# A change to a kernel

A Trainium2 kernel in Tile. Each change is traced through the code before it is run; then its result is given, and at the end why.

## The inputs

From the reference program:

~~~python
D_MODEL = 2048
BATCH = 1
SEQ = 512
DEPTH = 1
D_MIX = D_MODEL
HG_DK = 128
HG_DV = 128
HG_WIDTH = D_MIX // 2
HG_HEADS = HG_WIDTH // HG_DV
HG_QK = HG_HEADS * HG_DK
GDN_DK = 128
GDN_DV = 128
GDN_WIDTH = D_MIX - HG_WIDTH
GDN_HEADS = GDN_WIDTH // GDN_DV
GDN_QK = GDN_HEADS * GDN_DK
CONV_K = 4
CHUNK = 64
D_FF = 4 * D_MODEL
N_MOD = 6
EPS = 1e-6
HG_COLS = 2 * HG_QK + 2 * HG_WIDTH
GDN_CONV_CH = 2 * GDN_QK + GDN_WIDTH
GDN_COLS = GDN_CONV_CH + GDN_WIDTH + 2 * GDN_HEADS
IN_COLS = HG_COLS + GDN_COLS
kernel_name = "hybrid_hgrn2_gdn_parallel_heads_adaln"
_drawn_inputs = setup_inputs
def setup_inputs(seed: int = 0) -> dict:
    key = jax.random.key(seed)
    ks = jax.random.split(key, 20)
    f32 = jnp.float32
    nrm = lambda k, s, sc: jax.random.normal(k, s, f32) * sc
    gain = lambda k, s: 1.0 + 0.05 * jax.random.normal(k, s, f32)
    dtv = jnp.exp(jax.random.uniform(ks[13], (DEPTH, GDN_HEADS), f32, np.log(1e-3), np.log(1e-1)))
    return {
        "x": nrm(ks[0], (BATCH, SEQ, D_MODEL), 1.0),
        "c": nrm(ks[1], (BATCH, D_MODEL), 1.0),
        "w_ada": nrm(ks[2], (DEPTH, D_MODEL, N_MOD * D_MODEL), 0.5 * D_MODEL ** -0.5),
        "b_ada": nrm(ks[3], (DEPTH, N_MOD * D_MODEL), 0.02),
        "pre_mix_norm": gain(ks[4], (DEPTH, D_MODEL)),
        "post_mix_norm": gain(ks[5], (DEPTH, D_MODEL)),
        "pre_ffn_norm": gain(ks[6], (DEPTH, D_MODEL)),
        "post_ffn_norm": gain(ks[7], (DEPTH, D_MODEL)),
        "w_in": nrm(ks[8], (DEPTH, D_MODEL, IN_COLS), D_MODEL ** -0.5),
        "hg_lb_logits": nrm(ks[9], (DEPTH + 1, HG_HEADS, HG_DK), 0.5),
        "hg_norm": gain(ks[10], (DEPTH, HG_DV)),
        "gdn_conv_w": nrm(ks[11], (DEPTH, CONV_K, GDN_CONV_CH), CONV_K ** -0.5),
        "gdn_a_log": jnp.log(jax.random.uniform(ks[12], (DEPTH, GDN_HEADS), f32, 1.0, 16.0)),
        "gdn_dt_bias": dtv + jnp.log(-jnp.expm1(-dtv)),
        "gdn_norm": gain(ks[14], (DEPTH, GDN_DV)),
        "w_out": nrm(ks[15], (DEPTH, D_MIX, D_MODEL), D_MIX ** -0.5),
        "w_ff1": nrm(ks[16], (DEPTH, D_MODEL, D_FF), D_MODEL ** -0.5),
        "w_ff2": nrm(ks[17], (DEPTH, D_FF, D_MODEL), D_FF ** -0.5),
    }
def setup_inputs(seed=0):
    import zlib
    import numpy as np
    out = dict(_drawn_inputs(seed))
    spreads = {}
    factors = {'post_mix_norm': 3.543,
     'pre_ffn_norm': 3.63,
     'post_ffn_norm': 3.941,
     'hg_norm': 4.553,
     'gdn_norm': 5.726}
    for name, (base, spread) in spreads.items():
        noise = np.random.default_rng([zlib.crc32(name.encode()), seed]).standard_normal(out[name].shape)
        drawn = base * np.exp(spread * noise) if base else spread * noise
        out[name] = __import__('jax').numpy.asarray(drawn.astype(out[name].dtype))
    for name, factor in factors.items():
        out[name] = (out[name] * factor).astype(out[name].dtype)
    return out
~~~

## The kernel

This version passes the check below. Parts that the changes do not touch are left out, as marked.

~~~python
from contextlib import ExitStack
import concourse.bass as bass
import concourse.tile as tile
from concourse import mybir
from concourse._compat import with_exitstack
from concourse.masks import make_identity
F32 = mybir.dt.float32
F32R = mybir.dt.float32r
I16 = mybir.dt.int16
BF16 = mybir.dt.bfloat16
AF = mybir.ActivationFunctionType
ALU = mybir.AluOpType
# ... lines 13 to 18 stand in the diff
NCH = T // P
NH = 8
# ... lines 21 to 23 left out
C_HQ, C_HF, C_HI, C_HG = 0, 1024, 2048, 3072
C_GQ, C_GK, C_GV, C_GG, C_AB = 4096, 5120, 6144, 7168, 8192
class WeightStream:
    def __init__(self, nc, pool, plan, load_ahead, split_ahead, bufs):
        self.nc, self.pool, self.plan = nc, pool, plan
        self.la, self.sa, self.bufs = load_ahead, split_ahead, bufs
        self.on_get = None
        self.alt = None
        self.nl = self.ns = self.ng = 0
        self.raw, self.hl = {}, {}
    def _load(self):
        i = self.nl
        raw = self.pool.tile([P, 1024], F32, tag="raw", name=f"raw{i}", bufs=self.bufs[0])
# ... lines 37 to 42 left out
        self.raw[i] = raw
# ... lines 44 to 46 left out
        raw = self.raw.pop(i)
        pool, nb = self.pool, self.bufs
        if len(self.plan[i]) > 2:
            pool, nb = self.alt, (0, self.plan[i][2], self.plan[i][2])
        h = pool.tile([P, 1024], F32R, tag="wh", name=f"wh{i}", bufs=nb[1])
        lo = pool.tile([P, 1024], F32R, tag="wl", name=f"wl{i}", bufs=nb[2])
        self.nc.scalar.copy(out=h, in_=raw)
# ... lines 54 to 61 left out
    def get(self, key):
        i = self.ng
        assert self.plan[i][0] == key, (self.plan[i][0], key)
        n = len(self.plan)
        while self.nl < min(n, i + 1 + self.la):
            self._load()
            while self.ns < min(self.nl, i + 1 + self.sa):
                self._split()
        while self.ns < min(n, i + 1 + self.sa):
            self._split()
        self.ng += 1
        if self.on_get is not None:
            self.on_get()
        return self.hl.pop(i)
# ... lines 76 to 83 left out
):
    nc = tc.nc
    PSUM = bass.MemoryType.PSUM
    xf = x[0]
    outf = out[0]
    Wi, Wo, W1, W2 = w_in[0], w_out[0], w_ff1[0], w_ff2[0]
    Wa = w_ada[0].rearrange("(p r) n -> p r n", p=P)
    const = ctx.enter_context(tc.tile_pool(name="const", bufs=1))
    big = ctx.enter_context(tc.tile_pool(name="big", bufs=1))
    wpool = ctx.enter_context(tc.tile_pool(name="wpool", bufs=2))
# ... lines 94 to 101 left out
    def wrow(W, r, nb):
        return W[r : r + 256, nb * 512 : (nb + 1) * 512].rearrange("(k p) n -> p k n", p=P)
    start_groups = [("g", 0, C_GQ), ("g", 0, C_GV), ("h", 0, C_HQ), ("h", 0, C_HI), ("g", 1, C_GQ), ("g", 1, C_GV)]
    NB_FF = DFF // P
    RB = 4
    NR = NB_FF // RB
    plan = []
    for q in range(4):
        for g in start_groups:
            plan.append((("in", g, q), wpair(Wi, g[2] + g[1] * P, q)))
    def plan_in1(col):
# ... lines 113 to 138 stand in the diff
                plan.append((("f1", r * RB * P + g * 256, q), w256(W1, r * RB * P + g * 256, q)))
    def plan_f2(r):
        for nb in range(4):
            for hf in range(RB // 2):
                plan.append((("f2", r, nb, hf), wrow(W2, r * RB * P + hf * 256, nb)))
    for r in range(NR):
        plan_f1(r)
# ... lines 146 to 151 stand in the diff
    ones = const.tile([P, P], F32, name="ones")
    nc.gpsimd.memset(ones, 1.0)
    mhalf = const.tile([P, 16], F32, name="mhalf")
    nc.gpsimd.memset(mhalf, -0.5)
    triu = const.tile([P, P], F32, name="triu")
# ... lines 157 to 163 left out
    blk16 = const.tile([P, P], F32, name="blk16")
# ... lines 165 to 185 left out
    hH = big.tile([P, KT, T], F32R, tag="hH", name="hH")
    hL = big.tile([P, KT, T], F32R, tag="hL", name="hL")
# ... lines 188 to 198 left out
    nwh = const.tile([P, 2], F32, name="nwh")
    la = const.tile([P, NCH, NH], F32, name="la")
# ... lines 201 to 221 left out
    def ada_pool(a, ncol, r0, nr, acc, first):
        dst = acc if first else a
        for r in range(nr):
            s = slice(r * ncol, (r + 1) * ncol)
            nc.scalar.activation(out=dst[:, s], in_=a[:, s], func=AF.Copy, scale=c2[:, r0 + r : r0 + r + 1])
# ... lines 227 to 235 stand in the diff
                                identity=ident)
        ht = pool(kt)
        nc.scalar.activation(out=ht, in_=ps, func=AF.Identity, scale=scv[:, kt : kt + 1],
# ... lines 239 to 242 left out
    part_pool = partst.enter_context(tc.tile_pool(name="part", bufs=1))
    mixAst = ExitStack()
    mixA = mixAst.enter_context(tc.tile_pool(name="mixA", bufs=1))
    mixst = ExitStack()
    MIXA = ("up", "z", "th", "kT", "qT", "vT", "gate", "KS", "QP", "hf", "qs", "hv", "hgate")
    pools = {}
    def mt(tag, name, bufs=1, shape=(P, T), dt=F32):
        pool = mixA if tag in MIXA else pools["mix"]
        return pool.tile(list(shape), dt, tag=tag, name=name, bufs=bufs)
    heads = {}
    def conv_silu(u, blk, tag, name, bufs):
        up = mt("up", f"up{name}", 1, (P, T + 3))
        nc.gpsimd.memset(up[:, :3], 0.0)
        nc.scalar.copy(out=up[:, 3:], in_=u)
# ... lines 257 to 273 left out
    def gpre(kind, h, u):
        d = heads.setdefault(("g", h), {})
        if kind == C_GK:
            d["k"] = conv_silu(u, 8 + h, "kT", f"kT{h}", 2)
        elif kind == C_GQ:
            d["q"] = conv_silu(u, h, "qT", f"qT{h}", 1)
        elif kind == C_GV:
            d["v"] = conv_silu(u, 16 + h, "vT", f"vT{h}", 1)
        else:
            d["g"] = gate_of(u, f"ggate{h}", "gate")
    def hpre(kind, h, u):
        d = heads.setdefault(("h", h), {})
        if kind == C_HF:
            th = mt("th", f"hth{h}")
            nc.scalar.activation(out=th, in_=u, func=AF.Tanh, scale=0.5)
            d["KS"] = mt("KS", f"KS{h}")
            d["f"] = mt("hf", f"f{h}")
            nc.vector.tensor_scalar(out=d["f"], in0=th, scalar1=hga[:, h : h + 1], scalar2=hgb[:, h : h + 1],
                                    op0=ALU.mult, op1=ALU.add)
            nc.vector.tensor_scalar(out=d["KS"], in0=th, scalar1=hgan[:, h : h + 1], scalar2=hgb1[:, h : h + 1],
                                    op0=ALU.mult, op1=ALU.add)
        elif kind == C_HQ:
            d["qs"] = mt("qs", f"qs{h}")
            nc.scalar.copy(out=d["qs"], in_=u)
            d["QP"] = mt("QP", f"QP{h}")
            nc.vector.tensor_tensor(out=d["QP"], in0=u, in1=d["f"], op=ALU.mult)
        elif kind == C_HI:
            d["v"] = mt("hv", f"hvT{h}")
            nc.scalar.copy(out=d["v"], in_=u)
        else:
            d["g"] = gate_of(u, f"hgate{h}", "hgate")
    partial = {}
# ... lines 306 to 315 stand in the diff
        for tok in range(4):
            nc.sync.dma_start(out=xn4[:, tok, :], in_=xf[tok * P : (tok + 1) * P, :])
        vec = mt("U", "vec", 1, (114, P))
# ... lines 319 to 338 left out
        pv = sm("pv")
        nc.tensor.transpose(out=pv[:, :114], in_=vec, identity=ident[:114, :114])
        nc.scalar.copy(out=vecT, in_=pv[:, :114])
        pv = sm("pv2")
        nc.tensor.transpose(out=pv[:, :96], in_=cvr, identity=ident[:96, :96])
        nc.scalar.copy(out=convT, in_=pv[:, :96])
# ... lines 345 to 365 left out
        junk = sp.tile([P, 1024], BF16, name="junkx")
        for tok in range(4):
# ... lines 368 to 374 left out
        def blocks(g):
            return [(g[0], g[1], g[2]), (g[0], g[1], g[2] + 1024)]
# ... lines 377 to 386 stand in the diff
            nc.vector.tensor_tensor(out=abw[:, :, 16:32], in0=abraw, in1=abw[:, :, 0:16].bitcast(F32),
                                    op=ALU.subtract)
            pab = sm("pab")
# ... lines 390 to 425 left out
        for q in range(4):
# ... lines 427 to 429 left out
            for kp in range(2 * q, 2 * q + 2):
# ... lines 431 to 451 left out
                nc.vector.tensor_tensor(out=shm[:, ks], in0=pc[:, 2:4], in1=b_shm[:, ks], op=ALU.add)
                for kt in (2 * kp, 2 * kp + 1):
# ... lines 454 to 491 stand in the diff
    def bm(m, n=P):
# ... lines 493 to 506 stand in the diff
            rsqrt_to(rs, sso, 1.0 / P, EPS)
        else:
            nc.vector.tensor_tensor(out=rs, in0=sso, in1=rq, op=ALU.mult)
            nc.vector.tensor_tensor(out=rs, in0=rs, in1=rq, op=ALU.mult)
# ... lines 511 to 526 stand in the diff
    def gdn_rec(h):
        d = heads[("g", h)]
        kT, qT, vT = d["k"], d["q"], d["v"]
        hs = slice(h, h + 1)
        egh, ekh, tlh, bh = (t[:, :, h] for t in (eg, ekt, tl, beta))
        junk = mt("junk", f"junk{h}", 1, (P, P), BF16)
# ... lines 533 to 546 stand in the diff
        rsqrt_to(rr.rearrange("p a c -> p (a c)"), ss.rearrange("p a c -> p (a c)"), 1.0, 4 * EPS)
        rk, rq = rr[:, 0, :], rr[:, 1, :]
        sc = mt("gsc", f"gsc{h}", 1, (P, 4, NCH))
        rb, rho, nre, rqs = (sc[:, i, :] for i in range(4))
        nc.vector.tensor_tensor(out=rho, in0=rk, in1=bh, op=ALU.mult)
        nc.vector.tensor_scalar(out=rb, in0=rho, scalar1=0.5, scalar2=None, op0=ALU.mult)
# ... lines 553 to 563 stand in the diff
            nc.scalar.activation(out=qd[:, ch, :], in_=E[:, ch, :], func=AF.Exp, bias=gcum[:, ch, hs])
        nc.gpsimd.tensor_tensor(out=qd, in0=qd, in1=c3(qT), op=ALU.mult)
        nc.scalar.activation(out=E, in_=E, func=AF.Abs)
        nc.scalar.activation(out=E, in_=E, func=AF.Exp, scale=-1.0)
        Ap = mt("Ap", f"Ap{h}", 1, (P, NCH, P))
        at = mt("at", f"at{h}", 1, (P, NCH, P))
        rs = mt("Tm", f"rsm{h}", 1, (P, NCH, P))
        nc.gpsimd.tensor_tensor(out=rs, in0=bm(stril), in1=bc(rho), op=ALU.mult)
# ... lines 572 to 586 stand in the diff
        nc.vector.tensor_reduce(out=ad, in_=ya.rearrange("p c (b j) -> p c j b", b=8),
                                axis=mybir.AxisListType.X, op=ALU.add)
# ... lines 589 to 598 stand in the diff
        nc.vector.tensor_copy(out=uc, in_=bm(im16, 16))
# ... lines 600 to 605 left out
        U = mt("U", f"U{h}", 1, (P, NCH, P))
        nc.vector.tensor_tensor(
            out=U.rearrange("p c (b j) -> p c b j", b=8),
# ... lines 609 to 634 stand in the diff
        for ch in range(NCH):
            cs = slice(ch * P, (ch + 1) * P)
            if ch == 0:
# ... lines 638 to 671 stand in the diff
        at = mt("hat", f"hat{h}", 1, (P, NCH, P))
# ... lines 673 to 680 stand in the diff
            nb = T // (2 * b)
# ... lines 682 to 688 stand in the diff
            k4 = KS.rearrange("p (n two b) -> p n two b", two=2, b=b)
            nc.vector.tensor_tensor(out=q4[:, :, 1, :], in0=q4[:, :, 1, :],
                                    in1=tv[:, :, 0:1].broadcast_to([P, nb, b]), op=ALU.mult)
            nc.vector.tensor_tensor(out=k4[:, :, 0, :], in0=k4[:, :, 0, :],
                                    in1=tv[:, :, 1:2].broadcast_to([P, nb, b]), op=ALU.mult)
# ... lines 694 to 735 stand in the diff
    def ada_chunks():
        for seg in (4, 3, 2):
            for cb in range(4):
# ... lines 739 to 742 left out
        tiles = {}
        accs_ = {}
        for i, (seg, cb, r) in enumerate(todo):
# ... lines 746 to 769 left out
    steps = ada_rest()
    pace = {"on": False, "n": 0, "done": 0}
    total = sum(1 for e in plan if e[0][0] == "in1") - 12
    def on_get():
        if not pace["on"]:
            return
        pace["n"] += 1
        while pace["done"] * total < pace["n"] * 192:
# ... lines 778 to 835 stand in the diff
            xr.append(mp.tile([P, D], F32, tag=f"xr{tok}", name=f"xr{tok}"))
            nc.sync.dma_start(out=xr[tok], in_=xf[tok * P : (tok + 1) * P, :])
        ssy = mp.tile([P, 4, 4], F32, name="ssy")
        ssm = mp.tile([P, 2, 4], F32, name="ssm")
# ... lines 840 to 850 stand in the diff
            if nb < 3:
                return
            nc.vector.tensor_reduce(out=ssm[:, 0, tok : tok + 1], in_=ssy[:, tok, :],
                                    axis=mybir.AxisListType.X, op=ALU.add)
            rsqrt_to(rsm[:, 0, tok : tok + 1], ssm[:, 0, tok : tok + 1], 1.0 / D, EPS)
            for hf in range(2):
                cs = slice(hf * 1024, (hf + 1) * 1024)
                nc.vector.scalar_tensor_tensor(out=xr[tok][:, cs], in0=z[:, tok, cs], scalar=rsm[:, 0, tok : tok + 1],
                                               in1=xr[tok][:, cs], op0=ALU.mult, op1=ALU.add)
                nc.scalar.activation(out=junk, in_=xr[tok][:, cs], func=AF.Square,
                                     accum_out=ssy[:, tok, hf : hf + 1])
            nc.vector.tensor_tensor(out=ssm[:, 1, tok : tok + 1], in0=ssy[:, tok, 0:1], in1=ssy[:, tok, 1:2],
                                    op=ALU.add)
# ... lines 864 to 875 stand in the diff
                for tok in range(4):
                    out_mm(ps4[tok], w, r, tok, i == 0, i == 7)
            wl_ = [ws.get(("out", r, nb)) for r in OUT_PAIRS[n:]]
            for tok in range(4):
                for i, r in enumerate(OUT_PAIRS[n:]):
# ... lines 881 to 887 stand in the diff
            if kt == 0:
                h2H = big.tile([P, KT, T], F32R, tag="hH", name="h2H")
                h2L = big.tile([P, KT, T], F32R, tag="hL", name="h2L")
# ... lines 891 to 894 left out
            nc.vector.scalar_tensor_tensor(out=h2L[:, kt, :], in0=ht, scalar=shf[:, kt : kt + 1],
                                           in1=h2H[:, kt, :].bitcast(F32), op0=ALU.add, op1=ALU.subtract)
# ... lines 897 to 903 stand in the diff
        def ada_gtf():
# ... lines 905 to 910 left out
        def ff1(r):
            gH[r] = fp.tile([P, RB, T], F32R, tag="gH", name=f"gH{r}", bufs=2)
            gL[r] = fp.tile([P, RB, T], F32R, tag="gL", name=f"gL{r}", bufs=2)
            for g in range(RB // 2):
                col = r * RB * P + g * 256
                pss_ = [pj(f"pf{col}_{cb}") for cb in range(2)]
                for q in range(4):
                    wH, wL = ws.get(("f1", col, q))
                    for cb in range(2):
                        for kk in range(4):
                            kt = q * 4 + kk
                            cs = slice(cb * P, (cb + 1) * P)
                            mm3(pss_[cb], wH[:, kk, cs], wL[:, kk, cs], h2H[:, kt, :], h2L[:, kt, :],
                                kt == 0, kt == KT - 1)
                for cb in range(2):
# ... lines 926 to 930 left out
                    nc.scalar.copy(out=gH[r][:, j, :], in_=sq)
                    nc.vector.tensor_tensor(out=gL[r][:, j, :], in0=sq, in1=gH[r][:, j, :].bitcast(F32),
# ... lines 933 to 939 stand in the diff
                        ts = slice(tok * P, (tok + 1) * P)
# ... lines 941 to 952 left out
        steps = ada_gtf()
# ... lines 954 to 959 left out
        Gf = big.tile([P, D], F32, tag="hL", name="Gf")
        nc.sync.dma_start(out=Gf, in_=post_ffn_norm[0].partition_broadcast(P))
        for cb in range(4):
# ... lines 963 to 966 left out
        xr = big.tile([P, 4, D], F32, tag="hH", name="x2r")
        for tok in range(4):
# ... lines 969 to 972 left out
        junk = fp.tile([P, 512], BF16, name="junkf")
# ... lines 974 to 992 left out
def kernel(**inputs):
# ... lines 994 to 1000 left out
    for name in _INS:
        a = _np.ascontiguousarray(inputs[name])
        arrays[f"in_{name}_dram"] = a
        args.append(nc.dram_tensor(f"in_{name}_dram", a.shape, _mybir.dt.from_np(a.dtype), kind="ExternalInput").ap())
    for i, (shape, dtype) in enumerate(_OUTS):
        dt = _mybir.dt.from_np(_np.dtype(dtype))
        args.append(nc.dram_tensor(f"out_{i}_dram", shape, dt, kind="ExternalOutput").ap())
# ... lines 1008 to 1012 left out
~~~

## The check

Each version is built for the chip and then run in the instruction-level simulator with its race detector on. The run must end, and the outputs must be finite and agree with the reference within bounds. A version can fail by a data race, a semaphore race, a deadlock, NaN or inf, wrong values, a read of memory that it has not written, or a refusal by the build. The simulator fills memory that was never written with NaN and refuses most reads of bytes that still belong to an earlier tile. Tile gives a tile its slot at its first write; tiles of one tag take their slots in the order in which the code first writes them, while other ready work may be reordered; a deadlock over slots is found when the kernel is built. The race detector takes semaphore waits and drains, with what follows from them, as order. Queue order serves between TensorE's matmuls and transposes, except in the row-tile case below; on another engine it does not order a compute instruction's write after an earlier compute instruction's read, whatever the distance. It also counts as data races, when nothing orders them, two engines on one PSUM bank and 32-partition quadrant, reads included; two matmuls from different row tiles of one tiling mode into one bank and quadrant; and two Pool instructions in which different Q7 cores both read or both write the same 16 partitions, the cores being counted from each operand's start partition. A wait on an engine's compute instruction covers its earlier compute instructions. Most reads of SBUF or PSUM bytes last written under another tensor's name are refused, padding included.

## Change 1, to the kernel above

~~~diff
--- before.py
+++ after.py
@@ -13,6 +13,7 @@
 P = 128
 NADA = 4
 NLAST = 3
+SLACK = 1.0
 T = 512
 D = 2048
 KT = D // P
@@ -113,26 +114,19 @@
         for hf in range(2):
             plan.append((("in1", col, hf), w128(Wi, col, hf)))
     OUT_PAIRS = [8, 0, 10, 2, 12, 4, 14, 6]
-    def plan_out():
-        for nb in range(4):
-            for i, r in enumerate(OUT_PAIRS):
-                e = (("out", r, nb), wrow(Wo, r * P, nb))
-                plan.append(e + (NLAST,) if nb == 3 and i >= 8 - NLAST else e)
-    units = []
-    for h in range(NH):
-        units += [("gpre", h), ("grec", h), ("hpre", h), ("hrec", h), ("gfin", h), ("hfin", h)]
-    for kind, h in units:
-        if kind == "gpre" and h >= 2:
+    for h in range(1, NH):
+        if h >= 2:
             for cc in (C_GK, C_GQ, C_GV):
                 plan_in1(cc + h * P)
-        elif kind == "gfin" and h >= 2:
+        for cc in (C_HF, C_HQ, C_HI):
+            plan_in1(cc + h * P)
+        if h >= 2:
             plan_in1(C_GG + h * P)
-        elif kind == "hpre" and h >= 1:
-            for cc in (C_HF, C_HQ, C_HI):
-                plan_in1(cc + h * P)
-        elif kind == "hfin" and h >= 1:
-            plan_in1(C_HG + h * P)
-    plan_out()
+        plan_in1(C_HG + h * P)
+    for nb in (0, 0, 1, 2, 3):
+        for i, r in enumerate(OUT_PAIRS):
+            e = (("out", r, nb), wrow(Wo, r * P, nb))
+            plan.append(e + (NLAST,) if nb == 3 and i >= 8 - NLAST else e)
     def plan_f1(r):
         for g in range(RB // 2):
             for q in range(4):
@@ -146,6 +140,19 @@
         if r >= 1:
             plan_f2(r - 1)
     plan_f2(NR - 1)
+    psx = ctx.enter_context(tc.tile_pool(name="psx", bufs=1, space=PSUM))
+    def bank(tag, name):
+        return psx.tile([P, T], F32, tag=tag, name=name, bufs={"pj": 3, "wg": 2}.get(tag, 1))
+    clock = [0.0]
+    def mm(ps, lhsT, rhs, start=True, stop=True):
+        nc.tensor.matmul(ps, lhsT=lhsT, rhs=rhs, start=start, stop=stop)
+        n = 1
+        for k in rhs.shape[1:]:
+            n *= k
+        clock[0] += max(n, 256) / 512 * 0.2135 if rhs.dtype == F32R else max(n, 128) / 512 * 0.87
+    def tp(ps, in_):
+        nc.tensor.transpose(out=ps, in_=in_, identity=ident)
+        clock[0] += 0.107
     ws = WeightStream(nc, wpool, plan, 3, 1, (3, 2, 2))
     ident = const.tile([P, P], F32, name="ident")
     make_identity(nc, ident)
@@ -227,9 +234,9 @@
         if not first:
             nc.gpsimd.tensor_tensor(out=acc, in0=a, in1=acc, op=ALU.add)
     def mm3(ps, aH, aL, bH, bL, start, stop):
-        nc.tensor.matmul(ps, lhsT=aH, rhs=bH, start=start, stop=False)
-        nc.tensor.matmul(ps, lhsT=aH, rhs=bL, start=False, stop=False)
-        nc.tensor.matmul(ps, lhsT=aL, rhs=bH, start=False, stop=stop)
+        mm(ps, aH, bH, start, False)
+        mm(ps, aH, bL, False, False)
+        mm(ps, aL, bH, False, stop)
     def modulate(pool, ps, kt, xn, scv, shv):
         for tok in range(4):
             nc.tensor.transpose(out=ps[:, tok * P : (tok + 1) * P], in_=xn[tok][:, kt * P : (kt + 1) * P],
@@ -306,10 +313,10 @@
     with ExitStack() as st:
         sp = st.enter_context(tc.tile_pool(name="start", bufs=1))
         pools["mix"] = sp
-        psa = st.enter_context(tc.tile_pool(name="psa", bufs=1, space=PSUM))
-        pss = st.enter_context(tc.tile_pool(name="pss", bufs=2, space=PSUM))
+        sm_n = [0]
         def sm(name):
-            return pss.tile([P, T], F32, tag="sm", name=name)
+            sm_n[0] += 1
+            return bank(("sg", "sh")[sm_n[0] % 2], name)
         craw = sp.tile([P, KT], F32, name="craw")
         nc.sync.dma_start(out=craw, in_=c[0].rearrange("(p r) -> p r", p=P))
         xn4 = big.tile([P, 4, D], F32, tag="y", name="xn4")
@@ -377,10 +384,27 @@
         accs = {}
         for g in start_groups[:3]:
             for b in blocks(g):
-                accs[b] = psa.tile([P, T], F32, tag=f"acc{b[0]}{b[1]}_{b[2]}", name=f"acc{b[0]}{b[1]}_{b[2]}")
+                accs[b] = bank(("pj", "pj", "pj", "wg", "wg", "wh")[len(accs)], f"acc{b[0]}{b[1]}_{b[2]}")
         for g in start_groups[3:]:
             for b in blocks(g):
                 partial[b] = part_pool.tile([P, T], F32, tag="part", bufs=6, name=f"part{b[0]}{b[1]}_{b[2]}")
+        def start_group(gi, q, done=None):
+            wH, wL = ws.get(("in", start_groups[gi], q))
+            for cb, b in enumerate(blocks(start_groups[gi])):
+                ps = accs[b] if gi < 3 else sm(f"pp{b[0]}{b[1]}_{b[2]}_{q}")
+                for kk in range(4):
+                    kt = q * 4 + kk
+                    wi = cb * 4 + kk
+                    first = kk == 0 and (q == 0 or gi >= 3)
+                    last = kk == 3 and (q == 3 or gi >= 3)
+                    mm3(ps, wH[:, wi, :], wL[:, wi, :], hH[:, kt, :], hL[:, kt, :], first, last)
+                    yield 0
+                if gi >= 3:
+                    pt = partial[b]
+                    if q == 0:
+                        nc.scalar.copy(out=pt, in_=ps)
+                    else:
+                        nc.vector.tensor_tensor(out=pt, in0=ps, in1=pt, op=ALU.add)
         def decay_terms():
             abw = mt("kt", "abw", 1, (P, KT, 32), F32R)
             nc.vector.tensor_copy(out=abw[:, :, 0:16], in_=abraw)
@@ -454,38 +478,21 @@
                     modulate(lambda kt: mt("ht", f"ht{kt}", 2), sm(f"pt{kt}"), kt, xn, sc1, shm)
             if q == 3:
                 decay_terms()
-            for gi, g in enumerate(start_groups):
-                wH, wL = ws.get(("in", g, q))
-                for cb in range(2):
-                    b = blocks(g)[cb]
-                    ps = accs[b] if gi < 3 else sm(f"pp{b[0]}{b[1]}_{b[2]}_{q}")
-                    for kk in range(4):
-                        kt = q * 4 + kk
-                        wi = cb * 4 + kk
-                        first = kk == 0 and (q == 0 or gi >= 3)
-                        last = kk == 3 and (q == 3 or gi >= 3)
-                        mm3(ps, wH[:, wi, :], wL[:, wi, :], hH[:, kt, :], hL[:, kt, :], first, last)
-                    if gi >= 3:
-                        pt = partial[b]
-                        if q == 0:
-                            nc.scalar.copy(out=pt, in_=ps)
-                        else:
-                            nc.vector.tensor_tensor(out=pt, in0=ps, in1=pt, op=ALU.add)
-        for kind in (C_GK, C_GQ, C_GV, C_GG):
-            gpre(kind, 0, accs[("g", 0, kind)])
-        for kind in (C_HF, C_HQ):
-            hpre(kind, 0, accs[("h", 0, kind)])
+                continue
+            for gi in range(len(start_groups)):
+                for _ in start_group(gi, q):
+                    pass
     pools["mix"] = mixst.enter_context(tc.tile_pool(name="mix", bufs=1))
     psj = ctx.enter_context(tc.tile_pool(name="psj", bufs=3, space=PSUM))
-    psmx = mixst.enter_context(tc.tile_pool(name="psmx", bufs=1, space=PSUM))
     def pj(name):
-        return psj.tile([P, T], F32, tag="pj", name=name)
-    def pw(name, tag="wg", bufs=2):
-        return psmx.tile([P, NCH, P], F32, tag=tag, name=name, bufs=bufs)
+        return bank("pj", name)
+    def pw(name, tag="wg"):
+        return bank(tag, name).rearrange("p (c n) -> p c n", c=NCH)
     def pwh(name):
-        return pw(name, "wh", 1)
+        return pw(name, "wh")
     def pq(name, tag="sg"):
-        return psmx.tile([P, P], F32, tag=tag, name=name, bufs=1)
+        return bank(tag, name)[:, :P]
+    tokens = set()
     oT = big.tile([P, 16, T], F32, tag="y", name="oT")
     def bc(v, n=P):
         return v.unsqueeze(2).broadcast_to([P, NCH, n])
@@ -493,14 +500,15 @@
         return m.unsqueeze(1).broadcast_to([P, NCH, n])
     def c3(t):
         return t.rearrange("p (c n) -> p c n", c=NCH)
-    def project(col):
+    def project(col, out):
         ps = pj(f"pj{col}")
         for hf in range(2):
             wH, wL = ws.get(("in1", col, hf))
             for kk in range(8):
                 kt = hf * 8 + kk
                 mm3(ps, wH[:, kk, :], wL[:, kk, :], hH[:, kt, :], hL[:, kt, :], kt == 0, kt == KT - 1)
-        return ps
+                yield 0
+        out.append(ps)
     def finish_head(name, slot, osb, sso, nw, gate, rq=None):
         rs = mt("rs", f"rs{name}", 1, (P, NCH))
         if rq is None:
@@ -511,16 +519,16 @@
             rsqrt_to(rs, rs, 1.0 / P, EPS)
             nc.vector.tensor_tensor(out=rs, in0=rs, in1=rq, op=ALU.mult)
         nc.vector.tensor_tensor(out=osb, in0=osb, in1=bc(rs), op=ALU.mult)
+        yield 5.0
         po = pw(f"po{name}") if name[0] == "g" else pwh(f"po{name}")
         for ch in range(NCH):
-            nc.tensor.transpose(out=po[:, ch, :], in_=osb[:, ch, :], identity=ident)
+            tp(po[:, ch, :], osb[:, ch, :])
         nc.vector.scalar_tensor_tensor(out=oT[:, slot, :], in0=po.rearrange("p c n -> p (c n)"), scalar=nw, in1=gate,
                                        op0=ALU.mult, op1=ALU.mult)
     def gdn_decay(h):
         pg = pw(f"pg{h}")
         for ch in range(NCH):
-            nc.tensor.matmul(pg[:, ch, :], lhsT=la[:, ch, h : h + 1].broadcast_to([P, P]), rhs=triu,
-                             start=True, stop=True)
+            mm(pg[:, ch, :], la[:, ch, h : h + 1].broadcast_to([P, P]), triu)
         E = mt("E", f"E{h}", 1, (P, NCH, P))
         nc.vector.tensor_tensor(out=E, in0=pg, in1=bc(gcum[:, :, h]), op=ALU.subtract)
         heads.setdefault(("g", h), {})["E"] = E
@@ -533,14 +541,14 @@
         ss = mt("ss", f"ss{h}", 1, (P, 2, NCH))
         pk = pw(f"pk{h}")
         for ch in range(NCH):
-            nc.tensor.transpose(out=pk[:, ch, :], in_=kT[:, ch * P : (ch + 1) * P], identity=ident)
+            tp(pk[:, ch, :], kT[:, ch * P : (ch + 1) * P])
         for ch in range(NCH):
             nc.scalar.activation(out=junk, in_=pk[:, ch, :], func=AF.Square, accum_out=ss[:, 0, ch : ch + 1])
         kt = mt("kt", f"kt{h}", 1, (P, NCH, P))
         nc.vector.tensor_tensor(out=kt, in0=pk, in1=bc(ekh), op=ALU.mult)
         pqq = pw(f"pqq{h}")
         for ch in range(NCH):
-            nc.tensor.transpose(out=pqq[:, ch, :], in_=qT[:, ch * P : (ch + 1) * P], identity=ident)
+            tp(pqq[:, ch, :], qT[:, ch * P : (ch + 1) * P])
         for ch in range(NCH):
             nc.scalar.activation(out=junk, in_=pqq[:, ch, :], func=AF.Square, accum_out=ss[:, 1, ch : ch + 1])
         rr = mt("rr", f"rr{h}", 1, (P, 2, NCH))
@@ -553,11 +561,14 @@
         nc.vector.tensor_tensor(out=rho, in0=rho, in1=rk, op=ALU.mult)
         nc.vector.scalar_tensor_tensor(out=nre, in0=rho, scalar=-1.0, in1=egh, op0=ALU.mult, op1=ALU.mult)
         nc.vector.tensor_scalar(out=rqs, in0=rq, scalar1=P ** -0.5, scalar2=None, op0=ALU.mult)
+        yield 3.5
         pv = pw(f"pvv{h}")
         for ch in range(NCH):
-            nc.tensor.transpose(out=pv[:, ch, :], in_=vT[:, ch * P : (ch + 1) * P], identity=ident)
+            tp(pv[:, ch, :], vT[:, ch * P : (ch + 1) * P])
         vb = mt("vb", f"vb{h}", 1, (P, NCH, P))
         nc.vector.tensor_tensor(out=vb, in0=pv, in1=bc(rb), op=ALU.mult)
+        tokens.add(("v", h))
+        yield 2.0
         E = d["E"]
         qd = mt("qd", f"qd{h}", 1, (P, NCH, P))
         for ch in range(NCH):
@@ -572,15 +583,17 @@
         pkk = pw(f"pkk{h}")
         for ch in range(NCH):
             cs = slice(ch * P, (ch + 1) * P)
-            nc.tensor.matmul(pkk[:, ch, :], lhsT=kT[:, cs], rhs=kT[:, cs], start=True, stop=True)
+            mm(pkk[:, ch, :], kT[:, cs], kT[:, cs])
         nc.vector.tensor_tensor(out=Ap, in0=pkk, in1=E, op=ALU.mult)
         nc.vector.tensor_tensor(out=Ap, in0=Ap, in1=rs, op=ALU.mult)
+        yield 1.0
         pqk = pw(f"pqk{h}")
         for ch in range(NCH):
             cs = slice(ch * P, (ch + 1) * P)
-            nc.tensor.matmul(pqk[:, ch, :], lhsT=kT[:, cs], rhs=qT[:, cs], start=True, stop=True)
+            mm(pqk[:, ch, :], kT[:, cs], qT[:, cs])
         nc.vector.tensor_tensor(out=at, in0=pqk, in1=E, op=ALU.mult)
         nc.gpsimd.tensor_tensor(out=at, in0=at, in1=bm(triu), op=ALU.mult)
+        tokens.add(("q", h))
         ya = mt("ya", f"yad{h}", 1, (P, NCH, P))
         nc.vector.tensor_tensor(out=ya, in0=Ap, in1=bm(blk16), op=ALU.mult)
         ad = mt("ad", f"ad{h}", 1, (P, NCH, 16))
@@ -589,10 +602,11 @@
         X = mt("X", f"X{h}", 1, (P, NCH, 16, 16))
         nc.vector.tensor_tensor(out=X, in0=ad.unsqueeze(2).broadcast_to([P, NCH, 16, 16]),
                                 in1=im16.unsqueeze(1).unsqueeze(3).broadcast_to([P, NCH, 16, 16]), op=ALU.mult)
+        yield 6.0
         for half in range(2):
             xs = X[:, 2 * half : 2 * half + 2].rearrange("p c i j -> p (c i j)")
             pb = pw(f"pb{h}_{half}").rearrange("p c n -> p (c n)")
-            nc.tensor.matmul(pb, lhsT=blk16, rhs=xs, start=True, stop=True)
+            mm(pb, blk16, xs)
             nc.scalar.copy(out=xs, in_=pb)
         uc = mt("uc", f"uc{h}", 1, (P, NCH, 16))
         tmp = mt("utmp", f"utmp{h}", 1, (P, NCH, 16))
@@ -609,26 +623,30 @@
             in0=uc.unsqueeze(2).broadcast_to([P, NCH, 8, 16]),
             in1=blk16.rearrange("p (b j) -> p b j", b=8).unsqueeze(1).broadcast_to([P, NCH, 8, 16]),
             op=ALU.mult)
+        yield 9.0
         Tm = mt("Tm", f"Tm{h}", 1, (P, NCH, P))
         ptt = pw(f"ptt{h}")
         for ch in range(NCH):
-            nc.tensor.transpose(out=ptt[:, ch, :], in_=U[:, ch, :], identity=ident)
+            tp(ptt[:, ch, :], U[:, ch, :])
         nc.scalar.copy(out=Tm, in_=ptt)
+        yield 0.5
         for l in (4, 5, 6):
             py = pw(f"py{h}_{l}")
             for ch in range(NCH):
-                nc.tensor.matmul(py[:, ch, :], lhsT=Ap[:, ch, :], rhs=U[:, ch, :], start=True, stop=True)
+                mm(py[:, ch, :], Ap[:, ch, :], U[:, ch, :])
             Y = mt("ya", f"Y{h}_{l}", 1, (P, NCH, P))
             nc.vector.tensor_tensor(out=Y, in0=py, in1=bm(lmask[l]), op=ALU.mult)
+            yield 2.2
             pz = pw(f"pz{h}_{l}")
             for ch in range(NCH):
-                nc.tensor.matmul(pz[:, ch, :], lhsT=Tm[:, ch, :], rhs=Y[:, ch, :], start=True, stop=True)
+                mm(pz[:, ch, :], Tm[:, ch, :], Y[:, ch, :])
             nc.vector.tensor_tensor(out=U, in0=U, in1=pz, op=ALU.subtract)
             if l < 6:
                 pzt = pw(f"pzt{h}_{l}")
                 for ch in range(NCH):
-                    nc.tensor.matmul(pzt[:, ch, :], lhsT=Y[:, ch, :], rhs=Tm[:, ch, :], start=True, stop=True)
+                    mm(pzt[:, ch, :], Y[:, ch, :], Tm[:, ch, :])
                 nc.vector.tensor_tensor(out=Tm, in0=Tm, in1=pzt, op=ALU.subtract)
+            yield 2.8
         osb = mt("ya", f"osb{h}", 1, (P, NCH, P))
         sso = mt("sso", f"sso{h}", 1, (P, NCH))
         S = None
@@ -638,34 +656,41 @@
                 R = vb[:, 0, :]
             else:
                 p1 = pq(f"p1_{h}_{ch}")
-                nc.tensor.matmul(p1, lhsT=kT[:, cs], rhs=S, start=True, stop=True)
+                mm(p1, kT[:, cs], S)
                 R = mt("R", f"R{h}_{ch}", 2, (P, P))
                 nc.vector.scalar_tensor_tensor(out=R, in0=p1, scalar=nre[:, ch : ch + 1], in1=vb[:, ch, :],
                                                op0=ALU.mult, op1=ALU.add)
+                yield 1.5
             p2 = pq(f"p2_{h}_{ch}")
-            nc.tensor.matmul(p2, lhsT=U[:, ch, :], rhs=R, start=True, stop=True)
+            mm(p2, U[:, ch, :], R)
             vn = mt("vn", f"vn{h}_{ch}", 2, (P, P))
             nc.scalar.copy(out=vn, in_=p2)
-            po = pw(f"po{h}_{ch}")[:, 0, :]
-            if ch > 0:
-                nc.tensor.matmul(po, lhsT=qd[:, ch, :], rhs=S, start=True, stop=False)
-            nc.tensor.matmul(po, lhsT=at[:, ch, :], rhs=vn, start=ch == 0, stop=True)
+            yield 1.5
             if ch < NCH - 1:
                 p4 = pq(f"p4_{h}_{ch}")
-                nc.tensor.matmul(p4, lhsT=kt[:, ch, :], rhs=vn, start=True, stop=True)
+                mm(p4, kt[:, ch, :], vn)
                 Sn = mt("S", f"S{h}_{ch}", 2, (P, P))
                 if ch == 0:
                     nc.vector.tensor_copy(out=Sn, in_=p4)
                 else:
                     nc.vector.scalar_tensor_tensor(out=Sn, in0=S, scalar=tlh[:, ch : ch + 1], in1=p4,
                                                    op0=ALU.mult, op1=ALU.add)
+            po = pw(f"po{h}_{ch}")[:, 0, :]
+            if ch > 0:
+                mm(po, qd[:, ch, :], S, True, False)
+            mm(po, at[:, ch, :], vn, ch == 0, True)
+            if ch < NCH - 1:
                 S = Sn
             nc.vector.tensor_copy(out=osb[:, ch, :], in_=po)
             nc.scalar.activation(out=junk, in_=osb[:, ch, :], func=AF.Square, accum_out=sso[:, ch : ch + 1])
+            yield 1.0
+        tokens.add(("grec", h))
         d.update(osb=osb, sso=sso, rqs=rqs)
     def gdn_fin(h):
+        yield "gate_g", h
         d = heads.pop(("g", h))
-        finish_head(f"g{h}", 8 + h, d["osb"], d["sso"], nwh[:, 1:2], d["g"], d["rqs"])
+        yield from finish_head(f"g{h}", 8 + h, d["osb"], d["sso"], nwh[:, 1:2], d["g"], d["rqs"])
+        tokens.add(("gfin", h))
     def hg_rec(h):
         d = heads[("h", h)]
         f, KS, qs, QP, vT = (d[k] for k in ("f", "KS", "qs", "QP", "v"))
@@ -673,8 +698,9 @@
         pd = pwh(f"pd{h}")
         for ch in range(NCH):
             cs = slice(ch * P, (ch + 1) * P)
-            nc.tensor.matmul(pd[:, ch, :], lhsT=KS[:, cs], rhs=qs[:, cs], start=True, stop=True)
+            mm(pd[:, ch, :], KS[:, cs], qs[:, cs])
         nc.vector.tensor_tensor(out=at, in0=pd, in1=bm(ident), op=ALU.mult)
+        yield 1.2
         tot = f
         for l in range(7):
             b = 1 << l
@@ -682,7 +708,7 @@
             pa = pwh(f"pa{h}_{l}")
             for ch in range(NCH):
                 cs = slice(ch * P, (ch + 1) * P)
-                nc.tensor.matmul(pa[:, ch, :], lhsT=KS[:, cs], rhs=QP[:, cs], start=True, stop=True)
+                mm(pa[:, ch, :], KS[:, cs], QP[:, cs])
             nc.vector.copy_predicated(out=at, mask=bm(lmask[l].bitcast(I16)), data=pa)
             tv = tot[:, : 2 * nb].rearrange("p (n two) -> p n two", two=2)
             q4 = QP.rearrange("p (n two b) -> p n two b", two=2, b=b)
@@ -694,42 +720,51 @@
             nt = mt("tot", f"tot{h}_{l}", 2, (P, 256))
             nc.vector.tensor_tensor(out=nt[:, :nb], in0=tv[:, :, 0], in1=tv[:, :, 1], op=ALU.mult)
             tot = nt
+            yield 2.4
         pv = pwh(f"hpv{h}")
         for ch in range(NCH):
-            nc.tensor.transpose(out=pv[:, ch, :], in_=vT[:, ch * P : (ch + 1) * P], identity=ident)
+            tp(pv[:, ch, :], vT[:, ch * P : (ch + 1) * P])
         vk = mt("hvk", f"hvk{h}", 1, (P, NCH, P))
         nc.scalar.copy(out=vk, in_=pv)
+        tokens.add(("hv", h))
+        yield 1.2
         pk = pwh(f"hpk{h}")
         for ch in range(NCH - 1):
-            nc.tensor.transpose(out=pk[:, ch, :], in_=KS[:, ch * P : (ch + 1) * P], identity=ident)
+            tp(pk[:, ch, :], KS[:, ch * P : (ch + 1) * P])
         kk = mt("hkk", f"hk{h}", 1, (P, NCH, P))
         nc.scalar.copy(out=kk[:, : NCH - 1], in_=pk[:, : NCH - 1])
+        yield 1.5
         osb = mt("hosb", f"hosb{h}", 1, (P, NCH, P))
         sso = mt("hsso", f"hsso{h}", 1, (P, NCH))
         junk = mt("junk", f"hjunk{h}", 1, (P, P), BF16)
         S = None
         for ch in range(NCH):
             cs = slice(ch * P, (ch + 1) * P)
-            po = pwh(f"hpo{h}_{ch}")[:, 0, :]
-            nc.tensor.matmul(po, lhsT=at[:, ch, :], rhs=vk[:, ch, :], start=True, stop=ch == 0)
-            if ch > 0:
-                nc.tensor.matmul(po, lhsT=QP[:, cs], rhs=S, start=False, stop=True)
             if ch < NCH - 1:
                 p4 = pq(f"hp4_{h}_{ch}", "sh")
-                nc.tensor.matmul(p4, lhsT=kk[:, ch, :], rhs=vk[:, ch, :], start=True, stop=True)
+                mm(p4, kk[:, ch, :], vk[:, ch, :])
                 Sn = mt("hS", f"hS{h}_{ch}", 2, (P, P))
                 if ch == 0:
                     nc.vector.tensor_copy(out=Sn, in_=p4)
                 else:
                     nc.vector.scalar_tensor_tensor(out=Sn, in0=S, scalar=tot[:, ch : ch + 1], in1=p4,
                                                    op0=ALU.mult, op1=ALU.add)
+            po = pwh(f"hpo{h}_{ch}")[:, 0, :]
+            mm(po, at[:, ch, :], vk[:, ch, :], True, ch == 0)
+            if ch > 0:
+                mm(po, QP[:, cs], S, False, True)
+            if ch < NCH - 1:
                 S = Sn
             nc.vector.tensor_copy(out=osb[:, ch, :], in_=po)
             nc.scalar.activation(out=junk, in_=osb[:, ch, :], func=AF.Square, accum_out=sso[:, ch : ch + 1])
+            yield 1.5
+        tokens.add(("hrec", h))
         d.update(osb=osb, sso=sso)
     def hg_fin(h):
+        yield "gate_h", h
         d = heads.pop(("h", h))
-        finish_head(f"h{h}", h, d["osb"], d["sso"], nwh[:, 0:1], d["g"])
+        yield from finish_head(f"h{h}", h, d["osb"], d["sso"], nwh[:, 0:1], d["g"])
+        tokens.add(("hfin", h))
     gacc = []
     def ada_tile(name):
         return part_pool.tile([P, T], F32, tag="part", bufs=6, name=name)
@@ -778,58 +813,130 @@
             pace["done"] += 1
             next(steps, None)
     ws.on_get = on_get
-    for kind, h in units:
-        if kind == "gpre":
+    def gdn_thread():
+        for h in range(NH):
             gdn_decay(h)
-            if h == 1:
-                for cc in (C_GK, C_GQ, C_GV):
-                    gpre(cc, h, partial[("g", h, cc)])
-            elif h >= 2:
-                pace["on"] = True
-                for cc in (C_GK, C_GQ, C_GV):
-                    gpre(cc, h, project(cc + h * P))
-        elif kind == "grec":
-            gdn_rec(h)
-        elif kind == "hpre":
-            if h == 0:
+            yield "gpre", h
+            yield 3.0
+            yield from gdn_rec(h)
+            yield from gdn_fin(h)
+    def hg_thread():
+        for h in range(NH):
+            yield "hpre", h
+            yield 3.0
+            yield from hg_rec(h)
+            yield from hg_fin(h)
+    def out_mm(ps, w, r, tok, start, stop):
+        ts = slice(tok * P, (tok + 1) * P)
+        for i in range(2):
+            mm3(ps, oH[:, r + i, ts], oL[:, r + i, ts], w[0][:, i, :], w[1][:, i, :],
+                start and i == 0, stop and i == 1)
+    def fill_thread():
+        for gi in range(len(start_groups)):
+            yield from start_group(gi, 3)
+            if gi == 0:
+                gpre(C_GQ, 0, accs[("g", 0, C_GQ)])
+                gpre(C_GK, 0, accs[("g", 0, C_GK)])
+            elif gi == 1:
+                gpre(C_GV, 0, accs[("g", 0, C_GV)])
+                tokens.add(("gpre", 0))
+                gpre(C_GG, 0, accs[("g", 0, C_GG)])
+                tokens.add(("gate_g", 0))
+            elif gi == 2:
+                hpre(C_HF, 0, accs[("h", 0, C_HF)])
+                hpre(C_HQ, 0, accs[("h", 0, C_HQ)])
+            elif gi == 3:
                 hpre(C_HI, 0, partial[("h", 0, C_HI)])
+                tokens.add(("hpre", 0))
+                hpre(C_HG, 0, partial[("h", 0, C_HG)])
+                tokens.add(("gate_h", 0))
+        gpre(C_GK, 1, partial[("g", 1, C_GK)])
+        yield "q", 0
+        gpre(C_GQ, 1, partial[("g", 1, C_GQ)])
+        gpre(C_GV, 1, partial[("g", 1, C_GV)])
+        tokens.add(("gpre", 1))
+        pace["on"] = True
+        for h in range(1, NH):
+            out = []
+            if h >= 2:
+                for cc, need in ((C_GK, ("grec", h - 2)), (C_GQ, ("q", h - 1)), (C_GV, ("v", h - 1))):
+                    yield need
+                    yield from project(cc + h * P, out)
+                    gpre(cc, h, out.pop())
+                tokens.add(("gpre", h))
+            for cc, need in ((C_HF, ("hrec", h - 1)), (C_HQ, ("hrec", h - 1)), (C_HI, ("hv", h - 1))):
+                yield need
+                yield from project(cc + h * P, out)
+                hpre(cc, h, out.pop())
+            tokens.add(("hpre", h))
+            yield "gfin", h - 1
+            if h >= 2:
+                yield from project(C_GG + h * P, out)
+                gpre(C_GG, h, out.pop())
             else:
-                for cc in (C_HF, C_HQ, C_HI):
-                    hpre(cc, h, project(cc + h * P))
-        elif kind == "hrec":
-            hg_rec(h)
-        elif kind == "gfin":
-            if h >= 1:
-                gpre(C_GG, h, partial[("g", h, C_GG)] if h == 1 else project(C_GG + h * P))
-            gdn_fin(h)
-        else:
-            hpre(C_HG, h, partial[("h", 0, C_HG)] if h == 0 else project(C_HG + h * P))
-            hg_fin(h)
-    for _ in steps:
-        pass
-    ws.on_get = None
-    for cb in range(4):
-        cs = slice(cb * 512, (cb + 1) * 512)
-        wp = ada_tile(f"wpost{cb}")
-        nc.sync.dma_start(out=wp, in_=post_mix_norm[0, cs].partition_broadcast(P))
-        ps = pj(f"pgw{cb}")
-        nc.tensor.matmul(ps, lhsT=ones, rhs=gacc[cb], start=True, stop=True)
-        nc.vector.tensor_tensor(out=gacc[cb], in0=ps, in1=wp, op=ALU.mult)
+                gpre(C_GG, 1, partial[("g", 1, C_GG)])
+            tokens.add(("gate_g", h))
+            yield "hfin", h - 1
+            yield from project(C_HG + h * P, out)
+            hpre(C_HG, h, out.pop())
+            tokens.add(("gate_h", h))
+        for _ in steps:
+            pass
+        ws.on_get = None
+        for cb in range(4):
+            cs = slice(cb * 512, (cb + 1) * 512)
+            wp = ada_tile(f"wpost{cb}")
+            nc.sync.dma_start(out=wp, in_=post_mix_norm[0, cs].partition_broadcast(P))
+            ps = pj(f"pgw{cb}")
+            mm(ps, ones, gacc[cb])
+            nc.vector.tensor_tensor(out=gacc[cb], in0=ps, in1=wp, op=ALU.mult)
+        ps3 = [pj(f"pout0_{tok}") for tok in range(3)]
+        for i, r in enumerate(OUT_PAIRS):
+            for j in (r, r + 1):
+                yield ("gfin", j - 8) if r >= 8 else ("hfin", j)
+                nc.scalar.copy(out=oH[:, j, :], in_=oT[:, j, :])
+                nc.vector.tensor_tensor(out=oL[:, j, :], in0=oT[:, j, :], in1=oH[:, j, :].bitcast(F32),
+                                        op=ALU.subtract)
+            w = ws.get(("out", r, 0))
+            for tok in range(3):
+                out_mm(ps3[tok], w, r, tok, i == 0, i == 7)
+                yield 0
+        after.append(ps3)
+    after = []
+    oH = big.tile([P, 16, T], F32R, tag="hH", name="oH")
+    oL = big.tile([P, 16, T], F32R, tag="hL", name="oL")
+    with tc.manual_schedule(engines={mybir.EngineType.PE}):
+        fill = [fill_thread(), None]
+        recs = [[gdn_thread(), 0.0, None], [hg_thread(), 0.0, None]]
+        while fill[0] is not None or recs:
+            for t in recs:
+                if t[2] is not None and t[2] in tokens:
+                    t[2] = None
+                if t[2] is None and t[1] <= clock[0]:
+                    break
+            else:
+                t = None
+            if t is not None:
+                v = next(t[0], "end")
+                if v == "end":
+                    recs.remove(t)
+                elif isinstance(v, tuple):
+                    t[2] = v
+                else:
+                    t[1] = clock[0] + v * SLACK
+                continue
+            if fill[0] is not None and (fill[1] is None or fill[1] in tokens):
+                v = next(fill[0], "end")
+                fill = [None if v == "end" else fill[0], v if isinstance(v, tuple) else None]
+                continue
+            waits = [t[1] for t in recs if t[2] is None]
+            clock[0] = max(clock[0], min(waits))
     mixst.close()
     mixAst.close()
     x2d = dram.tile([T, D], F32, name="x2d")
     with ExitStack() as st:
         mp = st.enter_context(tc.tile_pool(name="mid", bufs=1))
         ws.alt = mp
-        psm = st.enter_context(tc.tile_pool(name="psm", bufs=4, space=PSUM))
-        pst = st.enter_context(tc.tile_pool(name="pst", bufs=1, space=PSUM))
-        oH = big.tile([P, 16, T], F32R, tag="hH", name="oH")
-        oL = big.tile([P, 16, T], F32R, tag="hL", name="oL")
-        for r in OUT_PAIRS:
-            for i in (r, r + 1):
-                nc.scalar.copy(out=oH[:, i, :], in_=oT[:, i, :])
-                nc.vector.tensor_tensor(out=oL[:, i, :], in0=oT[:, i, :], in1=oH[:, i, :].bitcast(F32),
-                                        op=ALU.subtract)
         z = big.tile([P, 4, D], F32, tag="y", name="z")
         xr = []
         for tok in range(4):
@@ -840,11 +947,6 @@
         rsm = mp.tile([P, 2, 4], F32, name="rsm")
         junk = mp.tile([P, 1024], BF16, name="junkm")
         R = mp.tile([P, T], F32, name="R")
-        def out_mm(ps, w, r, tok, start, stop):
-            ts = slice(tok * P, (tok + 1) * P)
-            for i in range(2):
-                mm3(ps, oH[:, r + i, ts], oL[:, r + i, ts], w[0][:, i, :], w[1][:, i, :],
-                    start and i == 0, stop and i == 1)
         def residual(ps, tok, nb):
             nc.scalar.activation(out=junk[:, :512], in_=ps, func=AF.Square, accum_out=ssy[:, tok, nb : nb + 1])
             nc.vector.tensor_tensor(out=z[:, tok, nb * 512 : (nb + 1) * 512], in0=ps, in1=gacc[nb], op=ALU.mult)
@@ -864,12 +966,18 @@
             rsqrt_to(rsm[:, 1, tok : tok + 1], ssm[:, 1, tok : tok + 1], 1.0 / D, EPS)
             dg = mp.tile([P, P], F32, tag="dg", name=f"dg{tok}")
             nc.vector.tensor_scalar(out=dg, in0=ident, scalar1=rsm[:, 1, tok : tok + 1], scalar2=None, op0=ALU.mult)
-            pr = psm.tile([P, T], F32, tag="pm", name=f"pr{tok}")
+            pr = bank("sh", f"pr{tok}")
             nc.tensor.matmul(pr[:, :P], lhsT=ones, rhs=dg, start=True, stop=True)
             nc.vector.tensor_copy(out=R[:, tok * P : (tok + 1) * P], in_=pr[:, :P])
             nc.sync.dma_start(out=x2d[tok * P : (tok + 1) * P, :], in_=xr[tok])
-        for nb in range(4):
-            ps4 = [pj(f"pout{nb}_{tok}") for tok in range(3)] + [pst.tile([P, T], F32, tag="p3", name=f"pout{nb}_3")]
+        for tok in range(3):
+            residual(after[0][tok], tok, 0)
+        ps = bank("sg", "pout0_3")
+        for i, r in enumerate(OUT_PAIRS):
+            out_mm(ps, ws.get(("out", r, 0)), r, 3, i == 0, i == 7)
+        residual(ps, 3, 0)
+        for nb in range(1, 4):
+            ps4 = [bank("pj", f"pout{nb}_{tok}") for tok in range(3)] + [bank("sg", f"pout{nb}_3")]
             n = 8 if nb < 3 else 8 - NLAST
             for i, r in enumerate(OUT_PAIRS[:n]):
                 w = ws.get(("out", r, nb))
@@ -881,7 +989,7 @@
                     out_mm(ps4[tok], wl_[i], r, tok, False, i == NLAST - 1)
                 residual(ps4[tok], tok, nb)
         for kt in range(KT):
-            ps = psm.tile([P, T], F32, tag="pm", name=f"pm{kt}")
+            ps = bank(("wg", "wg", "wh")[kt % 3], f"pm{kt}")
             for tok in range(4):
                 nc.tensor.transpose(out=ps[:, tok * P : (tok + 1) * P], in_=xr[tok][:, kt * P : (kt + 1) * P],
                                     identity=ident)
@@ -897,7 +1005,6 @@
     partst.close()
     with ExitStack() as st:
         fp = st.enter_context(tc.tile_pool(name="ff", bufs=1))
-        psg = st.enter_context(tc.tile_pool(name="psg", bufs=4, space=PSUM))
         y2 = big.tile([P, 4, D], F32, tag="y", name="y2")
         gacc2 = fp.tile([P, D], F32, tag="gacc", name="gacc2")
         gH, gL = {}, {}
@@ -933,7 +1040,7 @@
                                             op=ALU.subtract)
         def ff2(r, done=None):
             for nb in range(4):
-                ps4 = [psg.tile([P, T], F32, tag="pg", name=f"pg{r}_{nb}_{tok}") for tok in range(4)]
+                ps4 = [bank(("wg", "wg", "wh", "sg")[tok], f"pg{r}_{nb}_{tok}") for tok in range(4)]
                 for hf in range(RB // 2):
                     wH, wL = ws.get(("f2", r, nb, hf))
                     for tok in range(4):
~~~

### Trace

1. The hunks, in order.
- `SLACK = 1.0`: a pacing constant.
- Plan: "in1" entries now listed in a loop per head, in the same order as before; "out" entries for nb in (0, 0, 1, 2, 3).
- New pool `psx` with `bank` (tags pj 3, wg 2, others 1), plus `mm` and `tp` wrappers with a clock.
- `mm3` goes through `mm`.
- `psa` and `pss` removed; `sm` alternates tags "sh" and "sg".
- `accs` take tags pj, pj, pj, wg, wg, wh; generator `start_group` added.
- The q == 3 projection and head-0 `gpre`/`hpre` leave the start block; `psmx` removed; `psj` kept; `pj`, `pw`, `pq` use `bank`.
- `project`, `finish_head`, `gdn_rec`, `gdn_fin`, `hg_rec` and `hg_fin` become generators, the last four with tokens; `p4` moves before `po`.
- Three threads interleave under `tc.manual_schedule` for PE; `oH`/`oL` writes and block nb 0 for tok 0 to 2 move into `fill_thread`.
- Mid: `psm` and `pst` removed; `pr` on "sh", tok 3 on "sg", `pm` on wg/wh.
- FFN: `psg` removed; `ps4` on wg, wg, wh, sg.

2. Plan order. `fill_thread` asks per head for GK, GQ, GV (h ≥ 2), HF, HQ, HI, GG (h ≥ 2), HG, as the plan lists them. The start groups for q = 3 come first, before any "in1". Block nb 0 is fetched once in `fill_thread` and once in mid, matching (0, 0, 1, 2, 3). The assert in `get` holds throughout.

3. PSUM space. The Trainium skill, page PSUM — Partial Sum Buffer, gives 8 banks of 2 KiB per partition. Each `bank` tile is [128, 512] fp32, 2048 bytes. Tags pj 3 + wg 2 + wh 1 + sg 1 + sh 1 = 8 banks = 16384 bytes, the whole memory. Does `psj = ... tile_pool(name="psj", bufs=3, space=PSUM)` add three? `pj` now returns `bank("pj", name)`, and no printed line calls `psj.tile`, so that pool has no tile. The printed total is exactly 8.

4. Accumulator slots. `start_groups[:3]` is ("g",0,C_GQ), ("g",0,C_GV), ("h",0,C_HQ), and `blocks` adds 1024 to each column. In order:
- len 0: GQ (4096), pj
- len 1: GK (5120), pj
- len 2: GV (6144), pj
- len 3: GG (7168), wg
- len 4: HQ (0), wg
- len 5: HF (1024), wh

All six are first written at q = 0 in the start block. Both wg slots are therefore held: slot A by accGG, slot B by accHQ. Their last matmuls (q = 3) and their readers now sit in `fill_thread`.

5. The driver loop, first trips. `recs` is [gdn, 0.0, None], [hg, 0.0, None]. The test `t[2] is None and t[1] <= clock[0]` is true for gdn at once, since the clock is at least 0.
- Trip 1: `next(gdn_thread)` runs `gdn_decay(0)` before its first yield. That does `pg = pw(f"pg{h}")`, tag "wg", and emits four `mm(pg[:, ch, :], la..., triu)`. It then yields ("gpre", 0).
- Trip 2: hg yields ("hpre", 0) and emits nothing.
- Trip 3: both wait on tokens, so `fill_thread` starts `start_group(0, 3)`.

The traced PE order is thus pg0 matmuls, then q = 3 for GQ and GK, then GV and GG, then HQ and HF.

6. Can pg0 get a slot? It is the third tile of tag "wg", which has `bufs` 2. It needs accGG or accHQ released.
- accGG is released after `gpre(C_GG, 0, accs[("g", 0, C_GG)])` under `gi == 1`. That read follows the q = 3 matmuls of group 1.
- accHQ is released after `hpre(C_HQ, 0, ...)` under `gi == 2`, which follows the q = 3 matmuls of group 2.

Both sets of matmuls are traced after pg0's, inside `tc.manual_schedule(engines={mybir.EngineType.PE})`. The clock and the yields exist to set that PE order, and the block pins PE to it. The Trainium skill, page TensorE: Matmul & The Clock Gate, states that matmuls start and end in program order and only weight loads are pulled ahead. The cycle is: pg0 matmul waits for a wg slot; the slot waits for the reader of accGG or accHQ; that reader waits for a q = 3 matmul; that matmul stands behind pg0 on PE. In the old code `gdn_decay(0)` came after all six accumulators were consumed and used another pool. The body of `manual_schedule` is not printed; the cycle holds wherever it keeps traced order on PE.

7. Had pg0 been placed later, does the next wg use close? After token ("gpre", 0), gdn yields 3.0. Fill resumes in `start_group(2, 3)`: the `gi == 1` branch has no yield, so `gpre(C_GG, 0, ...)` was already emitted in the same turn as the token. `pk0` then takes slot A. `pqq0` needs another: either accHQ, whose 24 matmuls cost about 5.1 clock units against a delay of 3.0, or pk0's slot, freed by its ScalarE and VectorE readers. The readers of pk0 need no later matmul, so this one resolves.

8. Closed pool. `start_group` runs after the `ExitStack` of `sp` ends. It touches `ws`, `accs` and `sm` (all `psx` or `wpool`) and `partial` (`part_pool`), all still open. `gpre`/`hpre` use `mixA` tags. `decay_terms` still runs at q == 3 before `continue`.

9. A second slot conflict: tag "vT", bufs 1. After `yield "q", 0`, fill writes vT1. Token ("v", 0) is added before ("q", 0) in `gdn_rec`, so the transposes of vT0 precede it. kT has 2 slots, and kT2 waits on ("grec", 0). For h = 4, GK waits on ("grec", 2), GQ on ("q", 3), GV on ("v", 3); each frees the slot needed. For h = 7, HF waits on ("hrec", 6), after the last reads of KS, QP and `tot`.

10. `oH`/`oL`, tags hH and hL. Their first writes come after the last `project(C_HG + 7P)`, the last printed reader of `hH`; `ada_rest` lines are left out. Each row j waits for its gfin or hfin token, so `oT[:, j, :]` is written first. `ps3` holds three pj slots until mid, and the recurrent threads use no pj.

11. Mid. `z` has tag "y", shared with `oT`; its first write in `residual(after[0][0], 0, 0)` follows every read of `oT` in `fill_thread`. `pr` on "sh" is free there. In `ff2`, wg, wg, wh, sg give four slots while `ff1` uses pj; `ada_gtf` is left out.

12. Moved `p4`. `Sn` is written while `po` still reads `S`; tags "S" and "hS" have 2 slots, and `S = Sn` follows `po`. At ch 2, `Sn` reuses ch 0's slot, last read at ch 1. The values are unchanged.

13. Weighing. PSUM fits at exactly 8 banks on the printed lines, with the empty `psj` a lesser risk of refusal. The data flow in steps 8 to 12 closes. The wg cycle of step 6 arises at the very first instruction of the manual block and does not depend on timing; it falls away only if the manual schedule let later matmuls pass pg0. The forecast is a slot deadlock found at build.

Verdict before the run: it deadlocks (chance of passing: 10 in 100).

### Result

The version deadlocked.

~~~text
DeadlockException: Deadlock detected!
Tile upkT0_1661 (needed by I-1662, InstMemset from kernel.py::262) is waiting for a slot of tag 'up' of pool 'mixA' (bufs=1); all of that tag's slots are held by upqT0_1649.
Tile ada8192_0_2216 (needed by I-2217, InstDMACopy from kernel.py::220) is waiting for a slot of tag 'part' of pool 'part' (bufs=6); all of that tag's slots are held by partg1_4096_227, partg1_5120_228, partg1_6144_229, partg1_7168_230, parth0_2048_225, parth0_3072_226.
Tile wh20_1676 (needed by I-1678, InstTensorCopy from kernel.py::54) is waiting for a slot of tag 'wh' of pool 'wpool' (bufs=2); all of that tag's slots are held by wh18_1328, wh19_1621.
Tile raw23_1720 (needed by I-1721, InstDMACopy from kernel.py::42) is waiting for a slot of tag 'raw' of pool 'wpool' (bufs=3); all of that tag's slots are held by raw20_1325, raw21_1618, raw22_1673.
Tile uc1_2708 (needed by I-2710, InstTensorCopy from kernel.py::613) is waiting for a slot of tag 'uc' of pool 'mix' (bufs=1); all of that tag's slots are held by uc0_1938.
Tile pg0_1611 (needed by I-1612, InstMatmult from kernel.py::148) is waiting for a slot of tag 'wg' of pool 'psx' (bufs=2); all of that tag's slots are held by accg0_7168_222, acch0_0_223.
If the tiles on a line above must be live at the same time, raise bufs= for their tag or give some of them another tag.
  line 1115, in kernel: with _tile.TileContext(nc) as tc:
~~~

## Trying a fix

Step 6 of the trace found it: pg0_1611 waits for a wg slot, and accg0_7168_222 and acch0_0_223 hold both. Drawing pg0 after token ("gpre", 0) puts it behind group 1's matmuls and the gate read traced in the same fill turn, which frees accg0_7168.

~~~diff
--- before.py
+++ after.py
@@ -816,6 +816,6 @@
     def gdn_thread():
         for h in range(NH):
+            yield "gpre", h
             gdn_decay(h)
-            yield "gpre", h
             yield 3.0
             yield from gdn_rec(h)
~~~

At pg0 one wg slot needs only matmuls already traced; pk0 and pqq0 can reuse it while acch0_0 holds the other. The sg and sh tiles of start groups 3 to 5 stay open across yields. The four groups left after pg0 take about 20.5 clock units, while p2 is at least 40 away; hp4 has 23.7 against 10.2, less other threads' matmuls. A slot wait in left-out lines is the remaining risk. Chance of passing: 82 in 100.

The patched version deadlocked.

~~~text
DeadlockException: Deadlock detected!
Tile wh26_2286 (needed by I-2288, InstTensorCopy from kernel.py::54) is waiting for a slot of tag 'wh' of pool 'wpool' (bufs=2); all of that tag's slots are held by wh24_1924, wh25_2211.
Tile raw29_2346 (needed by I-2347, InstDMACopy from kernel.py::42) is waiting for a slot of tag 'raw' of pool 'wpool' (bufs=3); all of that tag's slots are held by raw26_1922, raw27_2209, raw28_2284.
Tile uc2_3568 (needed by I-3570, InstTensorCopy from kernel.py::613) is waiting for a slot of tag 'uc' of pool 'mix' (bufs=1); all of that tag's slots are held by uc1_2708.
Tile upqT2_3125 (needed by I-3126, InstMemset from kernel.py::262) is waiting for a slot of tag 'up' of pool 'mixA' (bufs=1); all of that tag's slots are held by upkT2_2964.
[cut]
~~~

### A second try, on top of the first

The first fault is gone; one it hid shows. The plan starts with 24 start entries, so wh24_1924 and wh25_2211 are head 1's HF weights, first used after ("hrec", 0). Their project is likely stopped on PE by poh0, traced inside it. Tag "junk" has one slot in gdn_rec and hg_rec. junk0 is written at pk0 and again in the last Square of gdn_rec(0). That is a cycle. Each scratch tile must live only inside one stretch without a yield. One junk tile per Square in both loops does this without more space. Tag "rs" already lives that briefly.

~~~diff
--- before.py
+++ after.py
@@ -683,4 +683,5 @@
                 S = Sn
             nc.vector.tensor_copy(out=osb[:, ch, :], in_=po)
+            junk = mt("junk", f"junk{h}_{ch}", 1, (P, P), BF16)
             nc.scalar.activation(out=junk, in_=osb[:, ch, :], func=AF.Square, accum_out=sso[:, ch : ch + 1])
             yield 1.0
@@ -737,5 +738,4 @@
         osb = mt("hosb", f"hosb{h}", 1, (P, NCH, P))
         sso = mt("hsso", f"hsso{h}", 1, (P, NCH))
-        junk = mt("junk", f"hjunk{h}", 1, (P, P), BF16)
         S = None
         for ch in range(NCH):
@@ -757,4 +757,5 @@
                 S = Sn
             nc.vector.tensor_copy(out=osb[:, ch, :], in_=po)
+            junk = mt("junk", f"hjunk{h}_{ch}", 1, (P, P), BF16)
             nc.scalar.activation(out=junk, in_=osb[:, ch, :], func=AF.Square, accum_out=sso[:, ch : ch + 1])
             yield 1.5
~~~

Each junk tile now waits only for a Square traced before it, whose matmuls also stand earlier on PE, so neither thread waits on a later one. The tag keeps one slot of the same size, and the arithmetic is unchanged. Remaining risks are the cut part of the message, left-out ada steps that share the part slots with partg1_7168 while head 1 is projected, and left-out helper tags used by both threads. Chance of passing: 80 in 100.

The patched version passed the check.

The pass confirms both repairs together; the patched version was not run on a chip, and neither hunk group was shown sufficient alone. The patch cures the faults. It gives up an overlap: `gdn_decay(h)` now waits for `("gpre", h)` for every head, where head 0 alone needed it. The second try's "must live only inside one stretch without a yield" is too strong: separate junk tags for the two threads would also break that cycle. No printed line of the second message names tag "junk"; its cycle was read from the code, and it is borne out by the pass, since the second try's diff only splits the junk tiles into shorter-lived ones.

## Why change 1 failed

The rule comes from the slot rule in the check and the order pinned on TensorE: what frees a slot must not depend on a matmul traced behind the one that waits for it. Before the change, `gdn_decay(0)` was traced after all six accumulators were consumed. A one-slot tag shared by two interleaved threads falls under the same rule, even for scratch that nobody reads; before, `gdn_rec(h)` was traced whole before `hg_rec(h)`.

On a chip. The build stops while the instructions are being ordered, so no program exists and nothing reaches a chip.

The trace in hindsight. The forecast was right, and step 6 decided it, on the slot map of step 4 and the emission order of step 5. Step 7 misassigns a count: accHQ has 12 matmuls at q = 3 (4 × 3), and 24 is all of group 2, accHF included. Step 6 rested on the unprinted body of `manual_schedule`; the deadlock bears out that traced order is kept on TensorE. The doubt over the empty `psj` is settled: the patched version keeps that pool and passes. Steps 10 and 11 rested partly on the left-out `ada_rest` and `ada_gtf`. The trace did not check the one-slot tag "junk", which both interleaved threads share; the second run deadlocked after the first cycle was broken, and shorter-lived junk tiles removed that deadlock.

To carry over. When a change merges PSUM pools into shared tags and fixes TensorE order by hand, list for each tag which tiles hold its slots at the first write of a new tile. Check that what frees a slot needs no matmul emitted behind one that waits, directly or through other tiles, for the new tile. When it also interleaves two threads, do the same for every SBUF tag that both use, scratch included.
